# A change to a kernel

A Trainium2 kernel in raw Bass. Each change is traced through the code before it is run; then its result is given, and at the end why.

## The inputs

From the reference program:

~~~python
D_MODEL = 1024
BATCH = 1
SEQ = 512
DEPTH = 1
N_META = 16
EPS = 1e-6
POOL_WINDOWS = (2, 4, 8, 16)
N_POOL_GROUPS = 4
D_POOL = D_MODEL // 2
POOL_GROUP = D_POOL // N_POOL_GROUPS
N_HEADS = 8
D_LAT = D_MODEL // 8
N_IDX_HEADS = 8
D_IDX = 32
INDEX_SCALE = (N_IDX_HEADS ** -0.5) * (D_IDX ** -0.5)
ATTN_SCALE = D_LAT ** -0.5
Q_BLOCK = 128
TOP_K_MAX = 256
D_CONV = D_MODEL // 2
CONV_WIDTH = 3
N_BRANCH = 3
D_FF = -(-8 * D_MODEL // (3 * 256)) * 256
SPLITS = (D_POOL, N_HEADS * D_LAT, D_LAT, N_IDX_HEADS * D_IDX, D_IDX,
          N_IDX_HEADS, D_CONV, D_CONV, D_CONV, N_BRANCH * D_MODEL)
N_IN = sum(SPLITS)
PLE_DIM = 256
HEAD_DIM = 64
FOX_HEADS = 8
SB_HEADS = 8
FOX_WIDTH = FOX_HEADS * HEAD_DIM
SB_WIDTH = SB_HEADS * HEAD_DIM
D_FF_2 = 2816
FORGET_BIAS_INIT = 2.0
IN_SIZES = (FOX_WIDTH, FOX_WIDTH, FOX_WIDTH, FOX_HEADS, SB_WIDTH, SB_WIDTH, SB_WIDTH, D_MODEL, D_MODEL)
IN_WIDTH = 3 * FOX_WIDTH + FOX_HEADS + 3 * SB_WIDTH + 2 * D_MODEL
def setup_inputs(seed=0):
    out = dict(first_inputs(seed))
    for name, value in second_inputs(seed + 1).items():
        if name != "x":
            out[name + "_2"] = value
    return out
def setup_inputs(seed=0):
    import zlib
    import numpy as np
    out = dict(_drawn_inputs(seed))
    spreads = {}
    factors = {'b_gate': 8.0,
     'kv_norm_g': 3.856,
     'ffn1_norm_2': 2.801,
     'forget_bias_2': 45.992,
     'q_norm_2': 8.0,
     'k_norm_2': 8.0,
     'ffn2_norm_2': 3.363,
     'ple_norm_2': 54.576}
    for name, (base, spread) in spreads.items():
        noise = np.random.default_rng([zlib.crc32(name.encode()), seed]).standard_normal(out[name].shape)
        drawn = base * np.exp(spread * noise) if base else spread * noise
        out[name] = __import__('jax').numpy.asarray(drawn.astype(out[name].dtype))
    for name, factor in factors.items():
        out[name] = (out[name] * factor).astype(out[name].dtype)
    return out
~~~

## The kernel

This version passes the check below. Parts that the changes do not touch are left out, as marked.

~~~python
from contextlib import ExitStack
import concourse.bass as bass
from concourse import mybir
F32 = mybir.dt.float32
F32R = mybir.dt.float32r
ACT = mybir.ActivationFunctionType
ALU = mybir.AluOpType
AX = mybir.AxisListType
P = 128
D = 1024
DK = D // P
T = 512
META = 16
TM = T + META
HALF = TM // 2
ROW = 576
QB = T // P
CH = 2048
CW = CH // DK
EPS = 1e-6
HEADS = 8
D_LAT = 128
ATTN_SCALE = D_LAT ** -0.5
D_IDX = 32
# ... lines 25 to 31 left out
UNITS = 4
TAKEN = -3.0e38
O_U, O_Q, O_C, O_QI, O_KI, O_CB, O_CC, O_CU, O_G = 0, 512, 1536, 1664, 1920, 1960, 2472, 2984, 3496
KW = D_IDX + HEADS
# ... lines 36 to 40 left out
C_PG, C_PP, N_CHUNKS = 169, 173, 174
# ... lines 42 to 51 left out
SCORES = [(q, h, k0, min(k0 + w, META + P * (q + 1)))
          for q in range(QB) for w in [META + P * (q + 1) if q < QB - 1 else HALF]
          for h in range(HEADS) for k0 in range(0, META + P * (q + 1), w)]
SCORE_LEAD = 4
def score_window(j, t):
    first = DK * (2 * j + t) - SCORE_LEAD
    return range(max(first, 0), min(first + DK, len(SCORES)))
def seen_from(j):
    return max(P * j - META, 0)
# ... lines 61 to 66 left out
def build(nc, I, out):
    with ExitStack() as ctx:
        def sb(name, shape, dt=F32):
            return ctx.enter_context(nc.sbuf_tensor(name, shape, dt))
        def sem(name):
            return ctx.enter_context(nc.semaphore(name))
# ... lines 73 to 76 left out
        eps = sb("eps", [P, 1])
        m8 = sb("m8", [P, 8])
        raw = sb("raw", [P, 2, CH])
# ... lines 80 to 86 stand in the diff
        ident = sb("ident", [P, P])
        identr = sb("identr", [P, P], F32R)
        ones = sb("ones", [P, P])
        causalr = sb("causalr", [P, P], F32R)
        strictr = sb("strictr", [P, P], F32R)
        first_start = (nc.sbuf_base + 31) // 32 * 32
# ... lines 93 to 103 left out
        lead = (128 - (nc.sbuf_base + 31) // 32 * 32) % 256 // 4
        if lead:
            sb("pad", [P, lead])
        start = (nc.sbuf_base + 31) // 32 * 32
        arena = sb("arena", [P, arena_cols])
        def at(name, off, shape, dt=F32):
            n = 1
            for s in shape[1:]:
                n *= s
            assert off + n <= arena_cols, name
            return nc.alloc_sbuf_tensor_at(name, shape, dt, offset=start + 4 * off)
        fh = at("fh", 0, [P, FK, T], F32R)
        fl = at("fl", FK * T, [P, FK, T], F32R)
# ... lines 117 to 123 stand in the diff
        ah = at("ah", 7424, [P, 4, T], F32R)
        al = at("al", 9472, [P, 4, T], F32R)
        coh = at("coh", 11520, [P, 4, T], F32R)
# ... lines 127 to 138 left out
        cv = [at("cv0", 20832, [P, TM])[:], at("cv1", 24432, [P, TM])[:]]
        cy = at("cy", 21360, [P, 4, T])
        pwt = at("pwt", 23408, [P, 4, P])
# ... lines 142 to 148 stand in the diff
        mh = at("mh", 11520, [P, DK, T], F32R)
        ml = at("ml", 15616, [P, DK, T], F32R)
# ... lines 151 to 173 left out
        fF = at("fF", 26624, [8, T])
        fFs = at("fFs", 27136, [8, T], F32R)
# ... lines 176 to 182 stand in the diff
        m2l = at("m2l", 20480, [P, DK, T], F32R)
        sg = at("sg", 0, [P, DK, T])
# ... lines 185 to 187 left out
        ps = ctx.enter_context(nc.psum_tensor("ps", [P, 8, 512], F32))
        raw_in = [sem("raw_in0"), sem("raw_in1")]
        raw_taken = sem("raw_taken")
        w_hi = sem("w_hi")
        w_lo = sem("w_lo")
        hi_part, lo_part = sem("hi_part"), sem("lo_part")
        tile_done = sem("tile_done")
        acc_free = sem("acc_free")
        consts, ones_done = sem("consts"), sem("ones_done")
        x_in = [sem(f"x_in{n}") for n in range(DK)]
        lat_in, lat_hi, lat_lo = [sem("lat_in0"), sem("lat_in1")], sem("lat_hi"), sem("lat_lo")
        vec_in, misc_in = sem("vec_in"), sem("misc_in")
        hq_ln = sem("hq_ln")
        sq_done, ssum_done, xh_done, x_split = sem("sq_done"), sem("ssum_done"), sem("xh_done"), sem("x_split")
        ss_done, rt_done, rs_done = sem("ss_done"), sem("rt_done"), sem("rs_done")
        dve_seq = sem("dve_seq")
        act_seq = sem("act_seq")
# ... lines 205 to 211 stand in the diff
            sem("csq_done"), sem("css_done"), sem("crt_done"), sem("c_done"), sem("c_turned"), sem("ctok_done"))
        pooled_done, mix_done, ah_done, a_split = sem("pooled_done"), sem("mix_done"), sem("ah_done"), sem("a_split")
        co_done, coh_done, co_split = sem("co_done"), sem("coh_done"), sem("co_split")
        sig_done, mul_done, m_done, mh_done, m_split = (
            sem("sig_done"), sem("mul_done"), sem("m_done"), sem("mh_done"), sem("m_split"))
        silu_done, h_done, h_hi, h_split = sem("silu_done"), sem("h_done"), sem("h_hi"), sem("h_split")
        xn_done, gain_done = sem("xn_done"), sem("gain_done")
        sq2_done, ssum2_done, ms2_done, rt2_done = sem("sq2_done"), sem("ssum2_done"), sem("ms2_done"), sem("rt2_done")
        att = {k: {n: sem(f"{k}_{n}") for n in (
            "lg_ready", "mx_done", "lg_read", "exp_done", "p_ready", "pt_ready", "pt_copy_a", "pt_copy_d", "pv_ready", "hi_done",
            "y_split", "st_hi", "st_lo", "st_dup0", "st_dup1", "o_half", "y_sum")} for k in ("dsa", "fox", "sb")}
        hq_done, hq_ss, hq_rt, hq_out = sem("hq_done"), sem("hq_ss"), sem("hq_rt"), sem("hq_out")
        rtok_turned, rtok_done = sem("rtok_turned"), sem("rtok_done")
        fz_done, ft_done, f_done, f_hi, f_rows, f_lo = (
            sem("fz_done"), sem("ft_done"), sem("f_done"), sem("f_hi"), sem("f_rows"), sem("f_lo"))
        v_hi, st_zero = sem("v_hi"), sem("st_zero")
        p_in, ph_done, p_split = sem("p_in"), sem("ph_done"), sem("p_split")
        o_done, o_out = sem("o_done"), sem("o_out")
        def bank(c, t):
            return 2 * t if isinstance(c, int) and (C_GB <= c < C_WB or C_SQ <= c < C_MX) else 4 * (c % 2) + 2 * t
        def n_cols(c):
# ... lines 233 to 237 left out
                if d <= c < d + 12 and (c - d) % 3 == 2:
                    return DOWN_K[2] * CW
# ... lines 240 to 245 stand in the diff
            return 5 - n % 2
        def out_bank(h):
# ... lines 248 to 252 left out
        def near(h):
            return slice(HEAD_DIM * (h % 2), HEAD_DIM * (h % 2) + HEAD_DIM)
        def far(h):
            return slice(HEAD_DIM * (1 - h % 2), HEAD_DIM * (1 - h % 2) + HEAD_DIM)
# ... lines 257 to 263 left out
        block = ctx.enter_context(nc.Block())
        @block.sync
        def _(sp):
# ... lines 267 to 274 left out
            def square(c, w, at_col, per=0, i=None):
                s = slot(c, DK, CW)
                sel = slice(at_col, at_col + CW) if isinstance(at_col, int) else bass.ds(sp.snap(at_col), CW)
# ... lines 278 to 282 left out
            def ffn(f, gate, up, down):
# ... lines 284 to 289 left out
                with sp.Fori(0, 2) as i:
                    for j in range(2):
                        sel = bass.ds(sp.snap(i * (2 * CW) + j * CW), CW)
                        for r, kn in enumerate(DOWN_K):
# ... lines 294 to 396 left out
        def _(pool):
# ... lines 398 to 409 left out
            def low(c, per=0, i=None):
                n = n_cols(c) // 4
                pool.wait_ge(w_hi, lin(c + 1, per, i))
                for part in range(4):
                    cs = slice(n * part, n * part + n)
                    ins = pool.tensor_tensor(wlo[:, c % 2, cs], raw[:, c % 2, cs], whi[:, c % 2, cs].bitcast(F32), ALU.subtract)
# ... lines 416 to 453 left out
            def low_of_part(c, part):
# ... lines 455 to 460 left out
                for z in range(2):
                    cs = slice(CW * k0 + half * z, CW * k0 + half * z + half)
                    ins = pool.tensor_tensor(wlo[:, c % 2, cs], raw[:, c % 2, cs], whi[:, c % 2, cs].bitcast(F32), ALU.subtract)
# ... lines 464 to 472 left out
            def pair_low(i):
                hi, lo = outputs_of(i)
# ... lines 475 to 500 left out
        def _(pe):
# ... lines 502 to 508 left out
            def chunk(c, hi, lo, per=0, i=None, X=None, full=(False, False), widths=(P, P), between=None, steps=None, ready=None):
# ... lines 510 to 514 left out
                for t in range(2):
# ... lines 516 to 520 left out
                    for k in range(DK):
# ... lines 522 to 528 left out
                        if full[t]:
                            for z in range(2):
                                cs = slice(HALF * z, HALF * z + HALF)
                                mm = passes(ps[0:m, b + z, 0:HALF], s, w_of, hi[:, k, cs], lo[:, k, cs], k == 0, k == DK - 1)
                        else:
                            cs = slice(0, T) if hi.shape[2] == T else slice(META, TM)
                            mm = passes(ps[0:m, b, :], s, w_of, hi[:, k, cs], lo[:, k, cs], k == 0, k == DK - 1)
                        if k == DK - 1:
                            mm.then_inc(tile_done, 1)
# ... lines 538 to 542 left out
            def norm_sums(S, c):
                pe.wait_ge(ssum_done, 9 * (S + 1))
                if S == 0:
                    for z in range(2):
                        mm = pe.matmul(ps[:, 5 + 2 * z, 0:HALF], ones[:], ssum[:, HALF * z:HALF * z + HALF], start=True, stop=True)
                else:
                    mm = pe.matmul(ps[:, bank(c + 1, 0) + 1, :], ones[:], ssum[:, META:TM], start=True, stop=True)
                if S == 2:
                    pe.wait_ge(ssum2_done, 9)
                    mm = pe.matmul(ps[:, bank(c + 1, 1) + 1, :], ones[:], ssum2, start=True, stop=True)
                mm.then_inc(ss_done, 1)
            def pair(c, hi_a, lo_a, hi_b, lo_b, per, i, second_ready=None):
                s = c % 2
                pe.wait_ge(w_lo, lin(c + 1, per, i))
                for t in range(2):
                    pe.wait_ge(acc_free, lin(2 * (c - 2) + t + 1, 2 * per, i))
                    for z, (h, l) in enumerate(((hi_a, lo_a), (hi_b, lo_b))):
                        if z and second_ready is not None:
                            pe.wait_ge(att["fox"]["y_split"], second_ready)
                        for k in range(4):
                            o = CW * (4 * z + k) + P * t
                            mm = passes(ps[:, bank(c, t) + z, :], s, lambda wt: wt[:, s, o:o + P],
                                        h[:, k, :], l[:, k, :], k == 0, k == 3)
                    mm.then_inc(tile_done, 1)
            def ffn(f, S, X):
# ... lines 568 to 574 left out
                with pe.Fori(0, 2) as i:
                    for j in range(2):
                        for r, kn in enumerate(DOWN_K):
# ... lines 578 to 581 left out
                            for t in range(2):
                                if r == 0:
                                    pe.wait_ge(acc_free, lin(2 * (c - 2 + j) + t + 1, 4 * j + 2 * t + 6, i))
                                for k in range(kn):
                                    o = CW * k + P * t
                                    mm = passes(ps[:, bank(c + j, t), :], cr % 2, lambda wt: wt[:, cr % 2, o:o + P],
                                                fh[:, k0 + k, :], fl[:, k0 + k, :], r == 0 and k == 0, r == 2 and k == kn - 1)
                                mm.then_inc(tile_done, 1)
# ... lines 590 to 592 left out
            def latent_sums():
                pe.wait_ge(csq_done, 1)
                for z in range(2):
                    mm = pe.matmul(ps[:, 5 + 2 * z, 0:HALF], ones[:], sq[:, HALF * z:HALF * z + HALF], start=True, stop=True)
                mm.then_inc(css_done, 1)
                for q in range(QB):
                    mm = pe.transpose(ps[:, 1, HEADS * q:HEADS * q + HEADS], kw[D_IDX:KW, META + P * q:META + P * q + P],
                                      ident[D_IDX:KW, D_IDX:KW])
                mm.then_inc(wi_turned, 1)
# ... lines 602 to 621 left out
            def turn_latents():
                pe.wait_ge(score_acc, len(SCORES))
                pe.wait_ge(c_done, 1)
                for q in range(QB):
                    pe.transpose(ps[:, 5, P * q:P * q + P], cT[:, P * q:P * q + P], ident[:])
# ... lines 627 to 633 stand in the diff
            def mix_pools():
                pe.wait_ge(misc_in, 32)
                pe.wait_ge(acc_free, 2 * C_CB)
# ... lines 637 to 649 left out
            def attention(A, read, scores, key_tiles, value_piece, bank_left, extra=0):
# ... lines 651 to 654 left out
                def step(n):
                    if n + 2 < QB * HEADS:
                        qk(n + 2)
                    h, q = divmod(n, QB)
                    if 1 <= n <= QB * HEADS:
# ... lines 660 to 665 stand in the diff
                        if q == 0:
                            bank_left(h - 1)
# ... lines 668 to 670 left out
                        key_tiles(n, q).then_inc(A["pt_ready"], 1)
                return qk, step
# ... lines 673 to 683 stand in the diff
                for j in range(q + 1):
                    pe.transpose(ps[:, 5, P * j:P * j + P], src[:, P * j:P * j + P], ident[:])
# ... lines 686 to 699 stand in the diff
            qk(1)
            for j in range(4):
# ... lines 702 to 709 left out
            with pe.Fori(0, 2) as i:
                for j in range(2):
                    chunk(C_WB + j, ath, atl, 2, i, ready=(att["dsa"]["y_split"], 0))
# ... lines 713 to 725 left out
            for q in range(QB):
                mm = pe.transpose(ps[:, 1, P * q:P * q + P], rs[:, META + P * q:META + P * q + P], ident[:])
            mm.then_inc(rtok_turned, 1)
# ... lines 729 to 734 left out
            def tokens(c, steps=None):
                s = c % 2
                pe.wait_ge(w_lo, c + 1)
                for t in range(2):
                    pe.wait_ge(acc_free, 2 * (c - (1 if c >= C_SQ else 2)) + t + 1)
                    for z in range(2):
                        q = 2 * t + z
                        o = ps[:, bank(c, t), CW * z:CW * z + CW]
                        for k in range(DK):
# ... lines 744 to 747 left out
                            mm = pe.matmul(o, tl, ch, start=False, stop=k == DK - 1)
                            if z and k == DK - 1:
                                mm.then_inc(tile_done, 1)
# ... lines 751 to 754 left out
            for k in range(DK):
                mm = passes(ps[0:HEADS, bank(C_FL, 0), :], 0, lambda wt: wt[:, C_FL % 2, HEADS * k:HEADS * k + HEADS],
                            xh[:, k, META:TM], xl[:, k, META:TM], k == 0, k == DK - 1)
            mm.then_inc(tile_done, 2)
# ... lines 759 to 791 left out
            def value_piece(h, j):
                o, v = ps[:, out_bank(h), P * j:T], values_of(h)
                if j == 0:
                    pe.wait_ge(F["pt_copy_a"], QB * (h + 1))
# ... lines 796 to 800 left out
            def second_step(n):
# ... lines 802 to 804 left out
                if n < SCORED:
                    if n >= 2:
                        pe.wait_ge(F["pt_copy_a"], n - 1)
                        pe.wait_ge(F["pt_copy_d"], n - 1)
                    pe.wait_ge(F["p_ready"], n + 1)
                    for j in range(q + 1):
                        mm = pe.transpose(ps[:, turn_bank(n), P * j:P * j + P], pu[:, n % UNITS, P * j:P * j + P], ident[:])
                    mm.then_inc(F["pt_ready"], 1)
# ... lines 813 to 844 left out
            for n in range(DK):
                if n >= 4:
                    pe.wait_ge(acc_free, 2 * C_PP + n - 3)
                for k in range(2):
                    o = D * k + P * n
                    mm = passes(ps[:, 2 * (n % 4) + 1, :], 0, lambda wt: wt[:, C_PP % 2, o:o + P],
                                pTh[:, k, :], pTl[:, k, :], k == 0, k == 1)
                mm.then_inc(tile_done, 1)
        @block.scalar
        def _(act):
            act.dma_start(vec[:, 0:V_ROWS], I["vec"]).then_inc(vec_in, 16)
            act.preload_act_table_set("sqrt_and_others")
            def high(c, per=0, i=None):
# ... lines 858 to 861 left out
                act.activation(whi[:, c % 2, 0:n], raw[:, c % 2, 0:n], ACT.Copy).then_inc(w_hi, 1)
# ... lines 863 to 880 left out
            def root(S):
                act.wait_ge(ss_done, S + 1)
                if S == 0:
                    act.activation(rt[:, 0:HALF], ps[:, 5, 0:HALF], ACT.Sqrt, bias=eps[:], scale=1.0 / D)
                    act.activation(rt[:, HALF:TM], ps[:, 7, 0:HALF], ACT.Sqrt, bias=eps[:], scale=1.0 / D).then_inc(rt_done, 1)
# ... lines 886 to 889 left out
            def ffn(f, S, gain):
                c = C_F[f]
                def up(c, n, per=0, i=None):
# ... lines 893 to 896 left out
                    act.activation(one(fh, lin(n, per, i)), tmp[:, 3, :], ACT.Copy).then_inc(h_hi, 1)
                root(S)
                if f == 1:
                    act.wait_ge(ms2_done, 1)
                    act.activation(rt[:, META:TM], ssum2, ACT.Sqrt, bias=eps[:], scale=1.0 / D).then_inc(rt2_done, 1)
# ... lines 902 to 925 left out
            for n in range(DK):
                if n in (0, 2):
                    z = n // 2
                    act.wait_ge(lat_in[z], 16)
                    act.activation(whi[:, 0, half * z:half * z + half], raw[:, 0, half * z:half * z + half],
                                   ACT.Copy).then_inc((lat_hi, w_hi)[z], 1)
# ... lines 932 to 934 left out
            for n in range(DK):
                if n >= 2:
                    act.wait_ge(ssum_done, n)
                act.activation((sq, rt)[n % 2][:], hT[:, n, :], ACT.Square).then_inc(sq_done, 1)
# ... lines 939 to 943 left out
            act.activation(kst[0:D_IDX, :], kw[0:D_IDX, :], ACT.Copy).then_inc(ks_hi, 1)
            high(C_QI + 2)
            act.wait_ge(acc_free, 2 * C_QI + 2)
            act.activation(qih[:], qiT[:], ACT.Copy).then_inc(qi_hi, 1)
            for g in range(4):
                act.activation(qst[0:D_IDX, g:HEADS:4, :],
                               qiT[D_IDX * g:D_IDX * g + D_IDX, :, :], ACT.Copy).then_inc(qst_hi, 1)
            act.wait_ge(css_done, 1)
            act.wait_ge(rs_done, 1)
            act.activation(rt[:, 0:HALF], ps[:, 5, 0:HALF], ACT.Sqrt, bias=eps[:], scale=1.0 / D_LAT)
            act.activation(rt[:, HALF:TM], ps[:, 7, 0:HALF], ACT.Sqrt, bias=eps[:], scale=1.0 / D_LAT).then_inc(crt_done, 1)
            high(C_Q + 2)
            def high_quarter(c, z):
# ... lines 957 to 959 left out
                cs = slice(CH // 4 * z, CH // 4 * z + CH // 4)
                ins = act.activation(whi[:, c % 2, cs], raw[:, c % 2, cs], ACT.Copy)
                if z == 3:
                    ins.then_inc(w_hi, 1)
            for n, (q, h, k0, k1) in enumerate(SCORES):
# ... lines 965 to 967 left out
                j, z = divmod(n + SCORE_LEAD + 1 - 2 * DK, 2 * DK)
# ... lines 969 to 972 left out
            act.activation(ctok[:, 0:QB, :].rearrange("p q d -> p (q d)"), ps[:, 5, :], ACT.Copy).then_inc(ctok_done, 1)
            act.activation(ctok[0:META, QB, :], ps[0:META, 7, 0:P], ACT.Copy).then_inc(ctok_done, 1)
# ... lines 975 to 979 left out
            for g in range(2):
                act.wait_ge(co_done, g + 1)
                act.activation(coh[:, g, :], co[:], ACT.Copy).then_inc(coh_done, 1)
            for g in range(4):
                act.wait_ge(mix_done, g + 1)
                act.activation(ah[:, g, :], ps[:, 2 * g + 1, :], ACT.Copy, scale=col(vec, V_PS + g)).then_inc(ah_done, 1)
            high(C_CB + 3)
            for g in range(2, 4):
                act.wait_ge(co_done, g + 1)
                act.activation(coh[:, g, :], co[:], ACT.Copy).then_inc(coh_done, 1)
            def gate(c, kind, q, bias, per, i):
                for t in range(2):
                    act.wait_ge(acc_free, lin(2 * c + t + 1, 2 * per, i))
# ... lines 993 to 998 stand in the diff
                    c = C_AC + 3 * q
                    high(c + 2, 6, i)
# ... lines 1001 to 1008 left out
            def copy_turned(A, n, bank_no, turned, heads_kept):
                h, q = divmod(n, QB)
# ... lines 1011 to 1015 left out
                act.activation(turned[:, 0:q + 1, P * q:P * q + P],
                               ps[:, bank_no, 0:P * (q + 1)].rearrange("p (j t) -> p j t", j=q + 1),
# ... lines 1018 to 1023 stand in the diff
                    act.wait_ge(A["pt_ready"], n - 1)
                probabilities(A, n, lm[:, n % 2, 0:w], pr[:, n % 2, 0:w])
            dsa_unit(0)
            dsa_unit(1)
            for slot in range(4 * 2 * DK):
                n = DSA_STEPS.get(slot)
                if n is not None:
                    if n % QB == QB - 1 and n >= QB:
                        h = n // QB - 1
                        act.wait_ge(A["pv_ready"], QB * (h + 1))
# ... lines 1034 to 1039 stand in the diff
                    high(C_GB + slot // (2 * DK) + 2)
            def merged(hi, n, t, buf, m0, per, i):
                act.wait_ge(m_done, lin(m0 + n, per, i))
                act.activation(one(hi, lin(n - 1, per, i)), buf, ACT.Copy).then_inc(mh_done, 1)
# ... lines 1044 to 1087 left out
            act.activation(fFs[:], fF[:], ACT.Copy).then_inc(f_hi, 1)
            act.wait_ge(consts, 16)
            for z in range(2):
                act.activation(kt2[z][far(z).start:far(z).start + HEADS, :], fF[:], ACT.Copy).then_inc(f_rows, 1)
            def values_high(c, t, v, j):
                act.wait_ge(tile_done, 2 * c + t + 1)
                for z in range(2):
                    q = 2 * t + z
                    ins = act.activation(v[:, q, j:j + 4, 0:HEAD_DIM],
                                         ps[:, bank(c, t), CW * z:CW * z + CW].rearrange("p (h d) -> p h d", h=4),
                                         ACT.Copy, scale=rtok[:, q:q + 1])
                ins.then_inc(v_hi, 1)
            def stack_high(A, h, q, k, q1, k1, read=None):
# ... lines 1101 to 1104 left out
                act.activation(q1[z][r, :], q[r, h // 2, :], ACT.Copy).then_inc(A["st_hi"], 1)
                act.activation(k1[z][r, :], k[r, h // 2, :], ACT.Copy).then_inc(A["st_hi"], 1)
# ... lines 1107 to 1114 left out
            def high_part(c, part):
# ... lines 1116 to 1119 left out
                act.activation(whi[:, c % 2, CW * k0:CW * k1], raw[:, c % 2, CW * k0:CW * k1],
                               ACT.Copy).then_inc(hi_part if part < 2 else w_hi, 1)
# ... lines 1122 to 1135 left out
            def pair_high(i):
                act.wait_ge(F["y_sum"], 2 * i + 2)
                act.activation(outputs_of(i)[0], ysum, ACT.Copy).then_inc(F["hi_done"], 1)
            def second_step(n):
# ... lines 1140 to 1150 left out
                if q == QB - 1 and h >= 1:
# ... lines 1152 to 1154 left out
                    act.activation(yhalf[0:HEAD_DIM, :], ps[HEAD_DIM:P, out_bank(h - 1), :], ACT.Copy).then_inc(F["o_half"], 1)
# ... lines 1156 to 1202 left out
        def _(dve):
            steps = [0]
            def link(ins):
                ins.then_inc(dve_seq, 1)
                steps[0] += 1
                dve.wait_ge(dve_seq, steps[0])
# ... lines 1209 to 1257 left out
            def update(n, b, factor, inc, per=0, i=None):
                x = one(hT, lin(n, per, i))[:, META:TM]
                stt(x, ps[:, b, :], factor, x, ALU.mult, ALU.add).then_inc(acc_free, inc)
            def ffn(f, S, factor, gain):
# ... lines 1262 to 1266 left out
                with dve.Fori(0, FK // 2) as i:
                    for j in range(2):
# ... lines 1269 to 1276 left out
                        dve.tensor_tensor(one(fl, nn), tmp[:, 3, :], one(fh, nn).bitcast(F32), ALU.subtract).then_inc(h_split, 1)
# ... lines 1278 to 1317 left out
            for n in range(DK):
                dve.wait_ge(sq_done, n + 1)
                dve.wait_ge(ssum_done, n + 1)
                dve.tensor_tensor(ssum[:], ssum[:], (sq, rt)[n % 2][:], ALU.add).then_inc(ssum_done, 1)
# ... lines 1322 to 1326 left out
            dve.tensor_tensor(kst[2 * D_IDX:3 * D_IDX, :], kw[0:D_IDX, :], kst[0:D_IDX, :].bitcast(F32), ALU.subtract).then_inc(ks_lo, 1)
# ... lines 1328 to 1331 left out
            for g in range(4):
                r = slice(D_IDX * g, D_IDX * g + D_IDX)
                dve.tensor_tensor(qst[D_IDX:2 * D_IDX, g:HEADS:4, :], qiT[r, :, :], qih[r, :, :].bitcast(F32),
                                  ALU.subtract).then_inc(qst_lo, 1)
            def query(c, t):
                done(c, t)
                stt(qT[:, 2 * (c - C_Q) + t, :], ps[:, bank(c, t), :], ATTN_SCALE, rsx, ALU.mult, ALU.mult).then_inc(acc_free, 1)
# ... lines 1339 to 1345 left out
            def add_score(n):
                q, h, k0, k1 = SCORES[n]
                r, a = ps[:, score_bank(n), 0:k1 - k0], sc[:, q, k0:k1]
# ... lines 1349 to 1351 left out
                stt(a, r, wi[:, q, h:h + 1], a, ALU.mult, ALU.add).then_inc(score_acc, 1)
            def search():
                for q in range(QB):
                    dve.wait_ge(score_acc, max(n for n in range(len(SCORES)) if SCORES[n][0] == q) + 1)
                    w = META + P * (q + 1)
                    s, diag = sc[:, q, 0:w], sc[:, q, w - P:w]
                    link(stt(diag, causal[:], -TAKEN / -NEG, diag, ALU.mult, ALU.add))
                    for _ in range(TOP_K // 8):
                        link(dve.max(m8[:], s))
                        link(dve.match_replace(s, m8[:], s, TAKEN))
                        yield
                    link(dve.tensor_scalar(s, s, TAKEN, NEG, ALU.not_equal, ALU.mult))
                    link(dve.tensor_tensor(diag, diag, causal[:], ALU.add))
# ... lines 1365 to 1375 left out
            link(dve.reciprocal(rc[:], rt[:]))
            stt(cT[:], cl[:], vec[:, V_KV:V_KV + 1], rc[:], ALU.mult, ALU.mult).then_inc(c_done, 1)
            def pool_group(g):
# ... lines 1379 to 1381 left out
                for d in range(g + 1):
                    sh, lo = 1 << d, (2 << d) - 1
                    nxt = win[:, d % 2, :]
                    link(dve.tensor_tensor(nxt[:, lo:TM], cur[:, lo:TM], cur[:, lo - sh:TM - sh], ALU.add))
                    cur = nxt
                stt(pooled[:, g, :], cur[:, META:TM], 1.0 / (2 << g), u[:, g, META:TM], ALU.mult, ALU.subtract).then_inc(pooled_done, 1)
# ... lines 1388 to 1393 stand in the diff
                pool_group(2 * j + 1)
            dve.wait_ge(pooled_done, 4)
            for j in range(2):
# ... lines 1397 to 1399 left out
            for j in range(2):
                for t in range(2):
                    scaled_full(cv[t], C_CU + j, t)
                for t in range(2):
                    g = 2 * j + t
                    dve.wait_ge(acc_free, 2 * (C_CU + j) + t + 1)
                    link(dve.tensor_tensor(cv[t], cv[t], cc[:, g, :], ALU.mult))
                    link(dve.tensor_scalar(cy[:, g, :], cv[t][:, META - 2:TM - 2], vec[:, V_CW + g:V_CW + g + 1], None, ALU.mult))
                    for r in (1, 2):
                        w = V_CW + 4 * r + g
                        link(stt(cy[:, g, :], cv[t][:, META - 2 + r:TM - 2 + r], vec[:, w:w + 1], cy[:, g, :], ALU.mult, ALU.add))
                some_search(5 - 3 * j)
            def gated_conv(c):
                for t in range(2):
# ... lines 1414 to 1421 left out
                    dve.tensor_tensor(col_[:, g, :], co[:], coh[:, g, :].bitcast(F32), ALU.subtract).then_inc(co_split, 1)
            gated_conv(C_CB)
            for g in range(4):
                dve.wait_ge(ah_done, g + 1)
                stt(al[:, g, :], ps[:, 2 * g + 1, :], vec[:, V_PS + g:V_PS + g + 1], ah[:, g, :].bitcast(F32),
# ... lines 1427 to 1432 stand in the diff
                    for kind in range(2):
                        for t in range(2):
                            scaled(tmp[:, 2 * kind + t, :], c + kind, t, 6, i)
                        some_search(4)
                    for t in range(2):
# ... lines 1438 to 1444 left out
                        dve.tensor_tensor(one(msum, lin(2 * q + t, 4, i)), tmp[:, t, :], tmp[:, 2 + t, :], ALU.add).then_inc(m_done, 1)
# ... lines 1446 to 1448 left out
            def normalise(A, n, probs):
                dve.wait_ge(A["exp_done"], n + 1)
                link(dve.reciprocal(rden[:, n:n + 1], den[:, n:n + 1]))
                dve.tensor_scalar(probs, probs, rden[:, n:n + 1], None, ALU.mult).then_inc(A["p_ready"], 1)
# ... lines 1453 to 1463 stand in the diff
                if n >= 2:
                    dve.wait_ge(edge_in, n - 1)
                dve.tensor_copy(edge[:, n % 2, :], ps[0:META, 6, P - META:P]).then_inc(A["pt_copy_d"], 1)
            def dsa_edge_in(n):
                h, q = divmod(n, QB)
                dve.wait_ge(A["pt_copy_d"], n + 1)
# ... lines 1470 to 1481 stand in the diff
                n = DSA_STEPS.get(slot)
                if n is None:
# ... lines 1484 to 1486 left out
                if n % QB == QB - 1 and n >= QB:
                    h = n // QB - 1
                    dve.wait_ge(A["hi_done"], h + 1)
                    dve.tensor_tensor(atl[:, h, :], ps[:, 7, :], ath[:, h, :].bitcast(F32),
                                      ALU.subtract).then_inc(A["y_split"], 1)
                if 1 <= n <= QB * HEADS:
# ... lines 1493 to 1498 stand in the diff
                nn = lin(n, per, i)
                dve.wait_ge(mh_done, lin(m0 + n + 1, per, i))
                dve.tensor_tensor(one(lo_part, nn), buf, one(hi_part, nn).bitcast(F32), ALU.subtract).then_inc(m_split, 1)
            with dve.Fori(0, 2) as i:
                for n in range(4):
# ... lines 1504 to 1509 left out
                    dve.tensor_tensor(g, g, one(msum, lin(n, 4, i)), ALU.add).then_inc(m_done, 1)
# ... lines 1511 to 1520 left out
            def head_normed(n):
# ... lines 1522 to 1524 left out
                if n < 4:
                    link(dve.tensor_scalar(r, r, -(HEAD_DIM ** -0.5), None, ALU.mult))
# ... lines 1527 to 1540 left out
            dve.tensor_scalar(fz[:], fz[:], fbias[:, 0:1], None, ALU.add).then_inc(fz_done, 1)
# ... lines 1542 to 1545 left out
            link(stt(fz[:], fz[:], 0.0, ft[:], ALU.min, ALU.subtract))
            dve.wait_ge(consts, 12)
            dve.tensor_tensor_scan(fF[:], fz[:], fz[:], 0.0, ALU.add, ALU.bypass).then_inc(f_done, 1)
            dve.wait_ge(f_done, 1)
            dve.wait_ge(f_hi, 1)
            for z in range(2):
                r = far(z).start + 32
                dve.tensor_tensor(kt2[z][r:r + HEADS, :], fF[:], fFs[:].bitcast(F32), ALU.subtract).then_inc(f_lo, 1)
# ... lines 1554 to 1571 left out
            def fox_low(n):
                q = n % QB
                hi, lo = (x[:, 0:q + 1, P * q:P * q + P] for x in (fpTh, fpTl))
                dve.wait_ge(F["pt_copy_a"], n + 1)
                dve.tensor_tensor(lo, ps[:, turn_bank(n), 0:P * (q + 1)].rearrange("p (j t) -> p j t", j=q + 1), hi.bitcast(F32),
                                  ALU.subtract).then_inc(F["pt_copy_d"], 1)
            def fox_sum(h):
# ... lines 1579 to 1581 left out
                dve.tensor_tensor(ysum[near(h), :], ps[0:HEAD_DIM, out_bank(h), :], yhalf[0:HEAD_DIM, :], ALU.add).then_inc(F["y_sum"], 1)
# ... lines 1583 to 1620 left out
            with dve.Fori(0, 2) as i:
                for q in range(2):
                    c = C_MX + q
                    for t in range(2):
# ... lines 1625 to 1633 left out
                        dve.tensor_tensor(g, g, g2, ALU.add).then_inc(m_done, 1)
# ... lines 1635 to 1638 left out
            for j in range(4):
                for t in range(2):
                    scaled(sg[:, 2 * j + t, :], C_PG + j, t)
                if j == 1:
                    for k in range(2):
                        dve.wait_ge(ph_done, k + 1)
                        dve.tensor_tensor(pTl[:, k, :], ptT[:, k, :], pTh[:, k, :].bitcast(F32), ALU.subtract).then_inc(p_split, 1)
# ... lines 1646 to 1681 left out
~~~

## The check

Each version is built for the chip and then run in the instruction-level simulator with its race detector on. The run must end, and the outputs must be finite and agree with the reference within bounds. A version can fail by a data race, a semaphore race, a deadlock, NaN or inf, wrong values, a read of memory that it has not written, or a refusal by the build. The simulator fills memory that was never written with NaN and refuses most reads of bytes that still belong to an earlier tile.

## Change 1, to the kernel above

~~~diff
--- before.py
+++ after.py
@@ -80,7 +80,9 @@
         whi = sb("whi", [P, 2, CH], F32R)
         wlo = sb("wlo", [P, 2, CH], F32R)
         rs = sb("rs", [P, TM])
+        rt_start = (nc.sbuf_base + 31) // 32 * 32
         rt = sb("rt", [P, TM])
+        sq_start = (nc.sbuf_base + 31) // 32 * 32
         sq = sb("sq", [P, TM])
         ssum_start = (nc.sbuf_base + 31) // 32 * 32
         ssum = sb("ssum", [P, TM])
@@ -117,7 +119,11 @@
         tmp = at("tmp", 2 * FK * T, [P, 4, T])
         sq2, ssum2 = tmp[:, 0, :], tmp[:, 1, :]
         cT = at("cT", 0, [P, TM])
-        ctok = at("ctok", 528, [P, QB + 1, P])
+        ctok = at("ctok", 528, [P, QB + 1, P], F32R)
+        ctokl = nc.alloc_sbuf_tensor_at("ctokl", [P, QB, P], F32R, offset=sq_start)
+        ctoke = nc.alloc_sbuf_tensor_at("ctoke", [META, P], F32R, offset=ssum_start)
+        cTh = at("cTh", 24896, [P, TM], F32R)
+        cTl = nc.alloc_sbuf_tensor_at("cTl", [P, TM], F32R, offset=rt_start)
         qT = at("qT", 1216, [P, HEADS, T])
         ath = at("ath", 1216, [P, HEADS, T], F32R)
         sc = at("sc", 5312, [P, QB, TM])
@@ -142,7 +148,11 @@
         co = at("co", 23920, [P, T])
         msum = at("msum", 15616, [P, DK, T])
         atl = at("atl", 7424, [P, HEADS, T], F32R)
-        pT = at("pT", 11520, [P, QB + 1, T])
+        qh = at("qh", 7424, [P, HEADS, T], F32R)
+        pT = at("pT", 11520, [P, QB + 1, T], F32R)
+        pTlo = at("pTlo", 25472, [P, QB, T], F32R)
+        pTe = at("pTe", 27520, [META, META], F32R)
+        edge = at("edge", 15328, [META, 2, META])
         lm = at("lm", 14080, [P, 2, TM])
         pr = at("pr", 23808, [P, 2, TM])
         gb = at("gb", 19712, [P, DK, T])
@@ -176,7 +186,6 @@
         sq1 = [at(f"sq1{z}", 25600 + 1536 * z, [P, T], F32R) for z in range(2)]
         sk1 = [at("sk10", 26112, [P, T], F32R), nc.alloc_sbuf_tensor_at("sk11", [P, T], F32R, offset=first_start)]
         sk2 = [at("sk20", 26624, [P, T], F32R), nc.alloc_sbuf_tensor_at("sk21", [P, T], F32R, offset=ssum_start)]
-        edge = rt[0:META, 0:2 * META].rearrange("p (z m) -> p z m", z=2)
         ysum, yhalf = rt[:, 0:T], sq[:, 0:T]
         gates = at("gates", 8192, [P, 2 * DK, T])
         m2h = at("m2h", 16384, [P, DK, T], F32R)
@@ -205,7 +214,8 @@
         ks_hi, ks_lo, qi_hi, qst_hi, qst_lo, wi_turned, wi_done = (
             sem("ks_hi"), sem("ks_lo"), sem("qi_hi"), sem("qst_hi"), sem("qst_lo"), sem("wi_turned"), sem("wi_done"))
         sc_zero = sem("sc_zero")
-        edge_in = sem("edge_in")
+        edge_in, pt_low = sem("edge_in"), sem("pt_low")
+        ct_hi, ct_split, ctok_split, q_hi, q_split = sem("ct_hi"), sem("ct_split"), sem("ctok_split"), sem("q_hi"), sem("q_split")
         ks_dup, qst_dup = sem("ks_dup"), sem("qst_dup")
         s_ready, relu_done, score_acc = sem("s_ready"), sem("relu_done"), sem("score_acc")
         csq_done, css_done, crt_done, c_done, c_turned, ctok_done = (
@@ -240,6 +250,12 @@
             return CH
         def raw_level(c, per, i):
             return lin(32 * (c // 2 + c % 2), 16 * per, i)
+        def split_scores(n):
+            return n >= QB and n % QB > 0
+        def score_parts(n):
+            w = META + P * (n % QB + 1)
+            first = w if w <= 512 else HALF if split_scores(n) else 512
+            return [slice(0, first)] + ([slice(first, w)] if first < w else [])
         def score_bank(n):
             return 2 * (n % 4) + 1
         def turn_bank(n):
@@ -627,7 +643,7 @@
                 pe.transpose(ps[0:META, 7, 0:P], cT[:, T:TM], ident[:]).then_inc(c_turned, 1)
             pe.wait_ge(score_acc, len(SCORES) - 2)
             chunk(C_U, xh, xl, full=(True, True), between=turn_latents)
-            pe.wait_ge(ctok_done, 2)
+            pe.wait_ge(ctok_split, 1)
             for c in range(C_U + 1, C_CB):
                 chunk(c, xh, xl, full=(True, True))
             chunk(C_CB, xh, xl)
@@ -660,6 +676,7 @@
                         pe.wait_ge(A["pt_copy_a"], n)
                         if extra:
                             pe.wait_ge(A["pt_copy_d"], n)
+                            pe.wait_ge(pt_low, n)
                     if extra and n >= 2:
                         pe.wait_ge(edge_in, min(n - 1, QB * HEADS))
                     if h >= 1:
@@ -673,11 +690,17 @@
             A = att["dsa"]
             def dsa_scores(n):
                 h, q = divmod(n, QB)
-                w = META + P * (q + 1)
-                b = 1 + 2 * (n % 2)
-                mm = pe.matmul(ps[:, b, 0:min(w, 512)], qT[:, h, P * q:P * q + P], cT[:, 0:min(w, 512)], start=True, stop=True)
-                if w > 512:
-                    mm = pe.matmul(ps[:, b + 1, 0:w - 512], qT[:, h, P * q:P * q + P], cT[:, 512:w], start=True, stop=True)
+                b, qs_ = 1 + 2 * (n % 2), slice(P * q, P * q + P)
+                if not split_scores(n):
+                    for z, cs in enumerate(score_parts(n)):
+                        mm = pe.matmul(ps[:, b + z, 0:cs.stop - cs.start], qT[:, h, qs_], cT[:, cs], start=True, stop=True)
+                    return mm
+                pe.wait_ge(q_split, h)
+                for z, cs in enumerate(score_parts(n)):
+                    o = ps[:, b + z, 0:cs.stop - cs.start]
+                    pe.matmul(o, qh[:, h, qs_], cTh[:, cs], start=True, stop=False)
+                    pe.matmul(o, qh[:, h, qs_], cTl[:, cs], start=False, stop=False)
+                    mm = pe.matmul(o, ath[:, h, qs_], cTh[:, cs], start=False, stop=True)
                 return mm
             def dsa_turn(n, q):
                 src = pr[:, n % 2]
@@ -686,14 +709,19 @@
                 return pe.transpose(ps[0:META, 6, 0:P], src[:, P * (q + 1):P * (q + 1) + META], ident[:])
             def dsa_piece(h, q):
                 o = ps[:, 7, :]
-                first = seen_from(q)
-                mm = pe.matmul(o[:, first:T], ctok[:, q, :], pT[:, q, first:T], start=q == 0, stop=False)
-                if q == QB - 1:
-                    mm = pe.matmul(o[:, seen_from(QB):T], ctok[0:META, QB, :], pT[0:META, QB, seen_from(QB):T], start=False, stop=True)
+                first, last = seen_from(q), q == QB - 1
+                for k, w, x in ((0, ctok, pT), (1, ctokl, pT), (2, ctok, pTlo)):
+                    mm = pe.matmul(o[:, first:T], w[:, q, :], x[:, q, first:T], start=q == 0 and k == 0, stop=False)
+                if last:
+                    e = o[:, seen_from(QB):T]
+                    pe.matmul(e, ctok[0:META, QB, :], pT[0:META, QB, seen_from(QB):T], start=False, stop=False)
+                    pe.matmul(e, ctoke[:], pT[0:META, QB, seen_from(QB):T], start=False, stop=False)
+                    mm = pe.matmul(e, ctok[0:META, QB, :], pTe[:], start=False, stop=True)
                 return mm
             def dsa_split(h):
                 if h >= 1:
                     pe.wait_ge(A["y_split"], h)
+            pe.wait_ge(ct_split, 1)
             qk, step = attention(A, "mx_done", dsa_scores, dsa_turn, dsa_piece, dsa_split, extra=1)
             pe.wait_ge(acc_free, 2 * (C_GB - 1))
             qk(0)
@@ -993,6 +1021,8 @@
                     g = tmp[:, 2 * kind + t, :]
                     b = {} if bias is None else {"bias": col(vec, lin(bias + 2 * q + t, 4, i))}
                     act.activation(g, g, ACT.Sigmoid, **b).then_inc(sig_done, 1)
+            act.wait_ge(c_done, 1)
+            act.activation(cTh[:], cT[:], ACT.Copy).then_inc(ct_hi, 1)
             act.preload_act_table_set("sigmoid_and_others")
             with act.Fori(0, 2) as i:
                 for q in range(2):
@@ -1018,6 +1048,9 @@
                                ACT.Copy).then_inc(A["pt_copy_a"], 1)
             A = att["dsa"]
             act.preload_act_table_set("exp_and_others")
+            def query_high(h):
+                act.activation(qh[:, h, P:T], qT[:, h, P:T], ACT.Copy).then_inc(q_hi, 1)
+            query_high(1)
             def dsa_unit(n):
                 w = META + P * (n % QB + 1)
                 if n >= 2:
@@ -1034,6 +1067,8 @@
                         act.activation(ath[:, h, :], ps[:, 7, :], ACT.Copy).then_inc(A["hi_done"], 1)
                     if n < QB * HEADS:
                         copy_turned(A, n, 5, pT, 1)
+                    if n + 2 < HEADS:
+                        query_high(n + 2)
                     if n + 2 < QB * HEADS:
                         dsa_unit(n + 2)
                 if slot % (2 * DK) == 2 * DK - 1:
@@ -1388,6 +1423,12 @@
             for j in range(2):
                 for t in range(2):
                     scaled_full(u[:, 2 * j + t, :], C_U + j, t)
+                    if (j, t) == (0, 0):
+                        dve.wait_ge(ctok_done, 2)
+                        dve.tensor_tensor(ctokl[:].rearrange("p q d -> p (q d)"), ps[:, 5, :],
+                                          ctok[:, 0:QB, :].rearrange("p q d -> p (q d)").bitcast(F32), ALU.subtract)
+                        dve.tensor_tensor(ctoke[:], ps[0:META, 7, 0:P], ctok[0:META, QB, :].bitcast(F32),
+                                          ALU.subtract).then_inc(ctok_split, 1)
                 some_search(5)
                 dve.wait_ge(acc_free, 2 * (C_U + j) + 2)
                 pool_group(2 * j)
@@ -1427,6 +1468,8 @@
                     ALU.mult, ALU.subtract).then_inc(a_split, 1)
             gated_conv(C_CB + 1)
             dve.wait_ge(co_split, 4)
+            dve.wait_ge(ct_hi, 1)
+            dve.tensor_tensor(cTl[:], cT[:], cTh[:].bitcast(F32), ALU.subtract).then_inc(ct_split, 1)
             for i in range(2):
                 for q in range(2):
                     c = C_AC + 3 * q
@@ -1453,11 +1496,15 @@
             A = att["dsa"]
             def dsa_unit(n):
                 w, b = META + P * (n % QB + 1), 1 + 2 * (n % 2)
+                halves = lambda x: x
                 logits = ps[:, b:b + 2, :].rearrange("p b k -> p (b k)")[:, 0:w]
+                if split_scores(n) and w > 512:
+                    halves = lambda x: x.rearrange("p (z k) -> p z k", z=2)
+                    logits = ps[:, b:b + 2, 0:HALF]
                 dve.wait_ge(A["lg_ready"], n + 1)
                 if n >= 2:
                     dve.wait_ge(A["exp_done"], n - 1)
-                dve.tensor_tensor_reduce(lm[:, n % 2, 0:w], logits, sc[:, n % QB, 0:w], -1.0, 3.0e38, ALU.add, ALU.min,
+                dve.tensor_tensor_reduce(halves(lm[:, n % 2, 0:w]), logits, halves(sc[:, n % QB, 0:w]), -1.0, 3.0e38, ALU.add, ALU.min,
                                          nmx[:, n:n + 1]).then_inc(A["mx_done"], 1)
             def dsa_edge(n):
                 dve.wait_ge(A["pt_ready"], n + 1)
@@ -1470,12 +1517,26 @@
                 if h >= 1:
                     dve.wait_ge(A["pv_ready"], min(n - QB + 2, QB * h))
                 c = seen_from(q + 1)
-                dve.tensor_copy(pT[0:META, q + 1, c:c + META], edge[:, n % 2, :]).then_inc(edge_in, 1)
-            for j in range(1, QB):
-                link(dve.memset(pT[:, j, seen_from(j):P * j], 0.0))
+                hi = pT[0:META, q + 1, c:c + META]
+                link(dve.tensor_copy(hi, edge[:, n % 2, :]))
+                dve.tensor_tensor(pTe[:] if q == QB - 1 else pTlo[0:META, q + 1, c:c + META], edge[:, n % 2, :], hi.bitcast(F32),
+                                  ALU.subtract).then_inc(edge_in, 1)
+            def dsa_low(n):
+                h, q = divmod(n, QB)
+                dve.wait_ge(A["pt_copy_a"], n + 1)
+                block = slice(P * q, P * q + P)
+                dve.tensor_tensor(pTlo[:, 0:q + 1, block], ps[:, 5, 0:P * (q + 1)].rearrange("p (j t) -> p j t", j=q + 1),
+                                  pT[:, 0:q + 1, block].bitcast(F32), ALU.subtract).then_inc(pt_low, 1)
+            def query_low(h):
+                dve.wait_ge(q_hi, h)
+                dve.tensor_tensor(ath[:, h, P:T], qT[:, h, P:T], qh[:, h, P:T].bitcast(F32), ALU.subtract).then_inc(q_split, 1)
+            for x in (pT, pTlo):
+                for j in range(1, QB):
+                    link(dve.memset(x[:, j, seen_from(j):P * j].bitcast(F32), 0.0))
             for n in range(2):
                 dsa_unit(n)
                 normalise(A, n, pr[:, n % 2, 0:META + P * (n % QB + 1)])
+            query_low(1)
             for slot in range(4 * 2 * DK):
                 if slot % DK == DK - 1:
                     scaled(gb[:, slot // DK, :], C_GB + slot // (2 * DK), slot // DK % 2)
@@ -1493,6 +1554,9 @@
                     dsa_edge_in(n - 1)
                 if n < QB * HEADS:
                     dsa_edge(n)
+                    dsa_low(n)
+                if n + 2 < HEADS:
+                    query_low(n + 2)
                 if n + 2 < QB * HEADS:
                     normalise(A, n + 2, pr[:, n % 2, 0:META + P * ((n + 2) % QB + 1)])
             def merged(lo_part, hi_part, buf, n, m0, per, i):
~~~

### Trace

1. Hunks in diff order.
- `rt_start`, `sq_start` record the SBUF addresses of `rt` and `sq`.
- `ctok` becomes F32R. New: `ctokl` on `sq`, `ctoke` on `ssum`, `cTh` at column 24896, `cTl` on `rt`.
- `qh` at 7424 (under `atl`); `pT` becomes F32R; `pTlo` at 25472, `pTe` at 27520, `edge` at 15328 instead of on `rt`.
- New semaphores `pt_low`, `ct_hi`, `ct_split`, `ctok_split`, `q_hi`, `q_split`; helpers `split_scores`, `score_parts`.
- PE: waits on `ctok_split`, `pt_low`, `ct_split`; three-pass scores and value pieces.
- ACT: writes `cTh` and `qh`. DVE: writes `ctokl`, `ctoke`, `cTl`, `pTlo`, `pTe`, and the low query over `qT`; 3-D operands in the max step; memsets of `pTlo`.

2. Arena extents. `qh` covers 7424 to 11520, `pT` 11520 to 14080, `lm` 14080 to 15136, `edge` 15328 to 15360, `msum` starts at 15616. `pr` covers 23808 to 24864, `cTh` 24896 to 25424, `pTlo` 25472 to 27520, `pTe` 27520 to 27536. The printed `sq1` ends at 27136+512 = 27648, so the arena is long enough. The other names in the omitted `at` lines cannot be placed.

3. Does `cTh` hit live bytes? `cv1` covers 24432 to 24960 and overlaps its first 64 columns. Its last use is the `cy` taps on DVE, before `gated_conv`. ACT writes `cTh` after `act.wait_ge(co_done, g + 1)` with g=3, whose producers follow the linked taps. `tmp`, if FK is 22 (D_FF 2816 over 128), covers 22528 to 24576, below it. The overlap is ordered.

4. `ctokl` and `ctoke`. `sq` is read by `latent_sums` on PE; `css_done`, then ACT's `crt_done`, then `link(dve.reciprocal(rc[:], rt[:]))` puts DVE after that read. `ssum`'s S=0 sums precede on the same PE queue. Sizes: 512 of 528 columns and 128 of 528. DVE reads banks 5 and 7 after `dve.wait_ge(ctok_done, 2)`, so ACT has left them. PE holds C_U+1 at `pe.wait_ge(ctok_split, 1)`. `turn_latents` sits between parts of chunk C_U and needs only `score_acc` and `c_done`, both earlier on DVE, so DVE's wait after `scaled_full` of (0,0) closes no cycle: ACT needs only `c_turned`.

5. `cTl` on `rt`. `rc` has consumed `rt` on the same DVE under `link`; `edge` has moved away. DVE waits `ct_hi`, which ACT gives after the fourth `coh` copy and `c_done`; the `coh` copies wait on `co_done`, already given. PE's `ct_split` wait covers both halves before the first split score. The next printed writer of `rt` belongs to a later norm, behind PE work that needs DSA outputs. No cycle and no overwrite is visible.

6. `query_high(1)` runs on ACT before any DSA wait and writes `qh[:,1,128:512]`, inside old `ah[:,1]`. Could the last `pair` still read `ah`? The DSA loop starts with `high(C_GB + slot // (2 * DK) + 2)`, so C_GB+1 was converted earlier, in the gate loop. It reuses the `whi` slot of C_GB-1, which is the last pair (c+2 of c=C_GB-3). The wait in `high` itself is omitted; without waiting for that pair to finish the base program would overwrite weights in use. It must be a completion of C_GB-1, which also ends the reads of `ah`. The suspicion closes on that inference.

7. The low query is written over `qT`: `ath` and `qT` are both at 1216. `query_low(h)` waits `q_hi` h, ACT has read `qT[:,h,128:512]`, and DVE subtracts in place with exactly equal addresses. Block q=0 keeps `qT[:,h,0:128]`, which the q=0 score reads in F32. Head 0 is never split. Counts: `query_high(1)` gives 1, n=0..5 give 2..7. PE for n=5 (h=1,q=1) waits `q_split` 1, given before the DVE loop. For n=9 it waits 2, in step 7; DVE gives it at n=0. Last, n=29 waits 7, given at n=5.

8. Reuse of `qh` and `ath` by outputs. At n=7 head 0 is stored; at n=11, head 1. ACT waits `pv_ready` 8 there, PE has long issued the scores n=4..7 and matmuls complete in program order by the Trainium skill's TensorE page. DVE's `atl` write waits `hi_done`. The last `query_high(7)` at n=5 touches `qh[:,7]`, stored only at the end. Closed.

9. Score banks and shapes. n=3: parts 0:512 and 512:528 in banks 3 and 4, and the flat view of 528 columns matches. n=7: two 264-column parts in banks 3 and 4; DVE takes `ps[:, 3:5, 0:264]` with `lm` and `sc` cut as z=2 by 264. n=5 (272) and n=6 (400) stay flat. Every part starts its own bank; C_GB chunks use banks 0 and 2. q=3 always has odd n, so bank 2 is never a score bank. One PSUM tensor input and one SBUF input suit VectorE.

10. Turned probabilities. ACT copies bank 5, then `dsa_low(n)` waits `pt_copy_a` n+1 before reading the same bank, so the two engines never meet there. PE's next transposes follow `pe.wait_ge(pt_low, n)`. At n=0 no count is needed; at n=32 it needs 32, given by n=31. DVE's chain at n is edge, low, `query_low(n+2)`, normalise; ACT's is copy, `query_high(n+2)`, `dsa_unit(n+2)`. The DVE waits of low, `query_low(n+2)` and normalise are each met by an ACT line in that trip, and ACT's later wait on normalise does not precede the query copy. No cycle.

11. Are all `pTlo` bytes written? Piece q reads columns `seen_from(q)` to 512. For q=1 that is 112 to 512: memset covers 112 to 128, the edge adds 16 partitions there, `dsa_low` writes blocks 1 to 3. q=3 reads 368 to 512, likewise. `pTe` is written whole for q=3 at each head, and pT row 4 columns 496 to 512 with it.

12. Overwrite of these by the next head: for n=4 the edge goes to row 1 and waits `pv_ready` min(2, 4) = 2, piece (0,1) being the second. For n=7 it waits 4, the last reader of `pTe`. `dsa_low(n)` inherits ACT's `pv_ready` wait through `pt_copy_a`; ACT's wait is in omitted lines, but it guards the same rows of `pT`, read by the same piece, whose last matmul carries the increment. Edge reads at n=7 (piece 3) need edge 3; PE waits `edge_in` 6.

13. Legality and values. Both operands of each new matmul are F32R, produced by Copy, subtract or `tensor_copy`; zeros come through a `bitcast(F32)` memset. The Trainium skill does not say whether such a memset is accepted as an F32R source; zero is exact either way. Products kept are hi·hi, hi·lo, lo·hi, on both scores and pieces, and the final 16-column group opens nothing new: bank 7 is started at q=0,k=0 over all 512 columns. No term is missing.

14. Weighing. No fault was found on the printed lines. The riskiest new accesses are `query_high(1)` over `ah`, closed by the slot reuse in `high` for C_GB+1, and `pTlo` at 25472, whose neighbours are partly unprinted. Next is the build's view of the F32R memset. The forecast is a pass, with the remaining doubt on a data race or a refusal.

Verdict before the run: it passes the check (chance of passing: 77 in 100).

### Result

The version passed the check. It also gave the right result on a Trainium2 chip.

## Why change 1 passed

A near version read memory that it had not written, or went out of bounds:

~~~text
RuntimeError: Attempt to read data for sbuf tensor ctoke_55 (id: 42) accessed memory that's potentially conflicting with
  - col__64 (line 116, 
~~~

From that version to this one:

~~~diff
--- before.py
+++ after.py
@@ -122,5 +122,5 @@
         ctok = at("ctok", 528, [P, QB + 1, P], F32R)
         ctokl = nc.alloc_sbuf_tensor_at("ctokl", [P, QB, P], F32R, offset=sq_start)
-        ctoke = at("ctoke", 15168, [META, P], F32R)
+        ctoke = nc.alloc_sbuf_tensor_at("ctoke", [META, P], F32R, offset=ssum_start)
         cTh = at("cTh", 24896, [P, TM], F32R)
         cTl = nc.alloc_sbuf_tensor_at("cTl", [P, TM], F32R, offset=rt_start)
~~~

The place that could most easily have broken is the home of `ctoke`. DVE fills it early, at `dve.tensor_tensor(ctoke[:], ps[0:META, 7, 0:P], ...)`, just after the first `scaled_full` of C_U. PE reads it only in the attention, at `pe.matmul(e, ctoke[:], ...)`. Its bytes must therefore survive the convolution, whose `gated_conv` writes `col_` in between.

This version keeps it on `ssum`: `offset=ssum_start`. The first norm's sums have read that buffer before `ctoke` is written. The later users named in print are the later norms and `sk21`; their exact places are left out, and the run reported no conflict there.

The near version put `ctoke` at arena column 15168, so it covered 15168 to 15296. Its message says that a read of `ctoke_55` conflicts with `col__64`. The offset of `col_` is not printed. It likely fills 13568 to 15616, between the end of `coh` (11520 + 2048) and `ml`, which would contain those columns. `col_` would then have replaced the 16-row low part before its read.

The rule comes from the check: most reads of bytes that still belong to an earlier tile are refused, here the read of those of the `col_` written over `ctoke`. `edge`, at 15328 to 15360, likely lies over the same `col_`. It is written only in the DSA loop, after `dve.wait_ge(co_split, 4)`.

The trace in hindsight. The forecast was right. Two are loose without changing their conclusions. Step 6 says that the DSA loop starts with `high(C_GB + slot // (2 * DK) + 2)`, which the code runs only where `slot % (2 * DK) == 2 * DK - 1`, first at slot 15. Step 10 names an ACT wait on normalise that no printed line shows; the printed wait is that of `normalise` on `exp_done`. Step 4 comes nearest to the deciding place, but it checks only who used `ssum` before and how the bytes fit ("512 of 528 columns and 128 of 528"). It does not follow `ctoke` from its early write across `gated_conv` to the value pieces, which is the span that broke the near version. Step 14 ranks `ah` and `pTlo` as riskiest and leaves `ctoke` out.

Steps 2, 4, 5, 6 and 12 lean in part on left-out lines: unseen arena names, ACT's wait on `c_turned`, later users of `rt`, the wait inside `high`, and ACT's `pv_ready` wait.

The pass settles the doubts about `pTlo`'s neighbours and the F32R memset for this build and simulation. The stated chip run gave the right result as well.

To carry over. When a new buffer is overlaid on existing memory and filled long before its read, list every tile sharing those bytes that is written between the fill and the last read, not only those used before the fill.
